# A change to a kernel

A Trainium2 kernel in raw Bass. Each change is traced through the code before it is run; then its result is given, and at the end why.

## The inputs

From the reference program:

~~~python
D_MODEL = 1024
BATCH = 1
SEQ = 256
DEPTH = 2
N_MIXERS = 4
HEAD_DIM = 64
N_HEADS = D_MODEL // HEAD_DIM
ROPE_THETA = 10000.0
RMS_EPS = 1e-6
NEG_INF = -1e30
ATTN_QBLOCK = 128
MOBA_BLOCK = 256
MOBA_TOPK = 3
MOBA_QCHUNK = 32
MLA_HEADS = N_HEADS
MLA_Q_LORA = 3 * D_MODEL // 8
MLA_KV_LORA = D_MODEL // 4
MLA_NOPE = HEAD_DIM
MLA_ROPE = HEAD_DIM // 2
MLA_V = HEAD_DIM
DIL_GROUPS = ((128, 1), (512, 4), (2048, 16))
DIL_HEADS = N_HEADS
DIL_BLOCK = 128
SB_HEADS = N_HEADS
SB_QBLOCK = 128
D_FF = ((8 * D_MODEL // 3 + 255) // 256) * 256
CONV_WIDTH = 3
CHUNK = 64
N_MIXERS_2 = 2
POOL_WINDOWS = (2, 4, 8, 16)
POOL_GROUPS = len(POOL_WINDOWS)
POOL_GW = D_MODEL // POOL_GROUPS
N_HEADS_2 = 16
HEAD_DIM_2 = D_MODEL // N_HEADS_2
LEFT_CHUNKS = 8
BAND_CHUNKS = LEFT_CHUNKS + 1
BAND = BAND_CHUNKS * CHUNK
REL_CLIP = 256
D_FF_2 = 2816
CONV_W = 3
N_A = (DEPTH + 1) // 2
N_B = DEPTH // 2
EPS = 1e-6
_drawn_inputs = setup_inputs
def setup_inputs(seed=0):
    out = dict(first_inputs(seed))
    for name, value in second_inputs(seed + 1).items():
        if name != "x":
            out[name + "_2"] = value
    return out
def setup_inputs(seed=0):
    import zlib
    import numpy as np
    out = dict(_drawn_inputs(seed))
    spreads = {}
    factors = {'norm_mix': 4.531,
     'b_q_norm': 8.0,
     'b_kv_norm': 8.0,
     'ffn_conv_b': 3.134,
     'mix_norm_2': 3.622,
     'ffn_norm_2': 3.356,
     'pool_b_2': 2.757,
     'attn_q_norm_2': 8.0,
     'attn_k_norm_2': 8.0,
     'attn_rel_bias_2': 5.712,
     'ffn_conv_b_2': 4.837}
    for name, (base, spread) in spreads.items():
        noise = np.random.default_rng([zlib.crc32(name.encode()), seed]).standard_normal(out[name].shape)
        drawn = base * np.exp(spread * noise) if base else spread * noise
        out[name] = jnp.asarray(drawn.astype(out[name].dtype))
    for name, factor in factors.items():
        out[name] = (out[name] * factor).astype(out[name].dtype)
    return out
~~~

## The kernel

This version passes the check below. Parts that the changes do not touch are left out, as marked.

~~~python
from contextlib import ExitStack
import numpy as np
import concourse.bass as bass
from concourse import mybir
F32 = mybir.dt.float32
F32R = mybir.dt.float32r
I32 = mybir.dt.int32
ALU = mybir.AluOpType
ACT = mybir.ActivationFunctionType
AX_X = mybir.AxisListType.X
S, D, KD = 256, 1024, 8
NF = 22
NG = 4
UNIT = 2048
RAW, RING = 3, 5
LOOK = 2
EPS = 1e-6
MAGIC = 1597463007.0
VECS = [("norm_mix", 16), ("norm_ffn", 16), ("norm_final", 8), ("mix_norm_2", 16), ("ffn_norm_2", 16),
        ("pool_b", 8), ("pool_scale", 8), ("b_q_norm", 3), ("b_kv_norm", 2), ("q_norm", 1), ("k_norm", 1),
        ("conv_w", 4 * 3 * NF), ("conv_b", 4 * NF)]
VEC_AT, VEC_N = {}, 0
# ... lines 23 to 25 left out
CONSTS = [("ident", 128), ("cos0", 128), ("sin0", 128), ("cos1", 64), ("sin1", 64), ("mask0", 384),
          ("mask3", 384)]
CON_AT, CON_N = {}, 0
# ... lines 29 to 33 left out
    def qkv(name):
        unit = lambda part, g: plan.append((name, part * 4 + g, KD, 256))
        for g in range(4):
            for part in (1, 0, 2):
                unit(part, g)
    def out(name):
        for m in range(4):
            plan.append((name, m, KD, 256))
    def ffn(layer):
        for i in range(11):
            plan.append((f"gate{layer}", i, KD, 256))
            plan.append((f"up{layer}", i, KD, 256))
        for m in range(4):
            for c, nk in enumerate((8, 8, 6)):
                plan.append((f"down{layer}_{c}", m, nk, 256))
# ... lines 49 to 65 left out
class Engine:
    def __init__(self, name, sem):
        self.name, self.sem, self.n, self.queue, self.seen = name, sem, 0, [], {}
    def wait(self, *tokens):
        for t in tokens:
            if t is None:
                continue
            sem, value = t
            if self.seen.get(id(sem), 0) < value:
                self.seen[id(sem)] = value
                self.queue.append(lambda e, sem=sem, value=value: e.wait_ge(sem, value))
    def do(self, fn, *tokens):
        self.wait(*tokens)
        self.n += 1
        self.queue.append(lambda e: fn(e).then_inc(self.sem, 1))
        return (self.sem, self.n)
    def quiet(self, fn, *tokens):
        self.wait(*tokens)
        self.queue.append(fn)
    def now(self):
        return (self.sem, self.n)
    def play(self, e):
        for fn in self.queue:
            fn(e)
def build(nc, dram, out):
    plan = unit_plan()
    with ExitStack() as ctx:
        def sb(name, shape, dt=F32, stack=ctx):
            return stack.enter_context(nc.sbuf_tensor(name, shape, dt))
        def sem(name):
            return ctx.enter_context(nc.semaphore(name))
        PE = Engine("pe", sem("s_pe"))
        AC = Engine("act", sem("s_act"))
        DV = Engine("dve", sem("s_dve"))
        PO = Engine("pool", sem("s_pool"))
        SP = Engine("sp", sem("s_sp"))
# ... lines 102 to 156 left out
        bank = [ctx.enter_context(nc.psum_tensor(f"bank{i}", [128, 512], F32)) for i in range(4)]
        SB = ctx.enter_context(nc.psum_tensor("SB", [128, 2, 512], F32))
        TB = ctx.enter_context(nc.psum_tensor("TB", [128, 2, 512], F32))
        def cst(name):
            n = dict(CONSTS)[name]
            return con[:, CON_AT[name]:CON_AT[name] + n]
        def vcol(name, i):
            return vec[:, VEC_AT[name] + i:VEC_AT[name] + i + 1]
# ... lines 165 to 171 left out
        def load_unit():
            n = stream["dma"]
            if n >= len(plan):
                return
            name, i, nk, w = plan[n]
            SP.wait(lo_t.get(n - RAW))
            SP.quiet(lambda e: e.dma_start(raw[n % RAW][:, 0:nk * w], dram[name][i]).then_inc(s_raw[n % RAW], 16))
            stream["dma"] += 1
        def raw_here(n):
            return (s_raw[n % RAW], 16 * (n // RAW + 1))
        def split_hi():
            n = stream["hi"]
            if n >= len(plan) or (n >= RING and n - RING not in used):
                return False
            _, _, nk, w = plan[n]
            hi_t[n] = AC.do(lambda e: e.activation(whi[n % RING][:, 0:nk * w], raw[n % RAW][:, 0:nk * w], ACT.Copy),
                            raw_here(n), used.get(n - RING))
            stream["hi"] += 1
            return True
        def split_lo():
            n = stream["lo"]
            if n >= stream["hi"]:
                return
            _, _, nk, w = plan[n]
            lo_t[n] = DV.do(lambda e: e.tensor_tensor(wlo[n % RING][:, 0:nk * w], raw[n % RAW][:, 0:nk * w],
                                                      whi[n % RING][:, 0:nk * w].bitcast(F32), ALU.subtract),
                            hi_t[n], raw_here(n), used.get(n - RING))
            stream["lo"] += 1
            load_unit()
        def ahead(n):
            if lazy["on"]:
                ready(n)
                lazy["n"] = n
                return
            while stream["hi"] < n + LOOK + 2 and split_hi():
                if stream["hi"] > 1:
                    split_lo()
            while stream["lo"] < min(stream["hi"], n + LOOK + 1):
                split_lo()
        lazy = {"on": False, "n": 0}
        def catch_up():
            if stream["hi"] < lazy["n"] + LOOK + 2:
                split_hi()
            if stream["lo"] < min(stream["hi"], lazy["n"] + LOOK + 1):
                split_lo()
        def ready(n):
            while stream["lo"] <= n:
                if stream["hi"] <= stream["lo"]:
                    assert split_hi()
                split_lo()
        def unit(n):
            _, _, nk, w = plan[n]
            r = n % RING
            return (whi[r][:, 0:nk * w].rearrange("p (k n) -> p k n", k=nk),
                    wlo[r][:, 0:nk * w].rearrange("p (k n) -> p k n", k=nk))
        at = {"unit": 0}
        def next_unit():
            at["unit"] += 1
            return at["unit"] - 1
        free = [[] for _ in range(4)]
        turn = {"n": 0}
        held = set()
        def take():
            while True:
                b = turn["n"] % 4
                turn["n"] += 1
                if b not in held:
                    return b
        def hold():
            b = take()
            held.add(b)
            return b
        def three(po, ah, al, bh, bl, start, stop, tokens=(), done=False):
            PE.quiet(lambda e: e.matmul(po, ah, bh, start=start, stop=False, skip_group_check=True), *tokens)
            PE.quiet(lambda e: e.matmul(po, ah, bl, start=False, stop=False, skip_group_check=True))
            last = lambda e: e.matmul(po, al, bh, start=False, stop=stop, skip_group_check=True)
            if done:
                return PE.do(last)
            PE.quiet(last)
        def tensorT(n, b, k0, k1, ch_t, act_h, act_l, first, last, kk=0, mt=2):
            wh, wl = unit(n)
            po = bank[b][:, :].rearrange("p (m s) -> p m s", m=2)
            tok = None
            for k in range(k0, k1):
                for m in range(mt):
                    end = last and k == k1 - 1
                    waits = [hi_t[n], lo_t[n], *ch_t(k + kk)] + (free[b] if first and k == k0 and m == 0 else [])
                    tok = three(po[:, m, :], wh[:, k, m * 128:(m + 1) * 128], wl[:, k, m * 128:(m + 1) * 128],
                                act_h[:, k + kk, :], act_l[:, k + kk, :],
# ... lines 261 to 265 left out
        def split_x_hi(k, gain, gi):
            g = vcol(gain, gi) if isinstance(gain, str) else gain[:, gi:gi + 1]
            a = AC.do(lambda e: e.activation(xh[:, k, :], xT[:, k, :], ACT.Copy, scale=g), x_t[k], t_vec, PE.now())
            def low():
                d = DV.do(lambda e: e.scalar_tensor_tensor(out=xl[:, k, :], in0=xT[:, k, :], scalar=g,
                                                           in1=xh[:, k, :].bitcast(F32), op0=ALU.mult,
                                                           op1=ALU.subtract), a)
                xs_t[k] = [a, d]
            return low
        def split_x(k, gain, gi):
            split_x_hi(k, gain, gi)()
# ... lines 277 to 286 left out
            def add():
                ss_t["t"] = sq_free["t"] = DV.do(
                    lambda e: e.tensor_tensor(ssum[:, :, :], ssum[:, :, :], dst[:, :, :], ALU.add), a, ss_t["t"])
# ... lines 290 to 292 left out
        def scaled_squares(c):
            dst = ssum2 if c == 0 else sq2
            for m in range(2):
                a = AC.do(lambda e, m=m: e.activation(dst[:, m, :], xT[:, 2 * c + m, :], ACT.Square,
                                                      scale=vcol("norm_final", 2 * c + m)), x_t[2 * c + m],
                          ss2["sq"], t_vec)
            ss2["t"] = a if c == 0 else DV.do(lambda e: e.tensor_tensor(ssum2[:, :, :], ssum2[:, :, :], sq2[:, :, :],
                                                                        ALU.add), a, ss2["t"])
            ss2["sq"] = ss2["t"] if c else None
        def rsqrt(v, y, t, tok):
            tok = DV.do(lambda e: e.tensor_scalar(t.bitcast(I32), v.bitcast(I32), 1, None,
                                                  ALU.logical_shift_right), tok)
            tok = DV.do(lambda e: e.tensor_scalar(y.bitcast(I32), t.bitcast(I32), -1.0, MAGIC, ALU.mult,
                                                  ALU.add), tok)
            for _ in range(3):
                tok = DV.do(lambda e: e.scalar_tensor_tensor(out=t, in0=y, scalar=-0.5, in1=v, op0=ALU.mult,
                                                             op1=ALU.mult), tok)
                tok = DV.do(lambda e: e.tensor_tensor(t, t, y, ALU.mult), tok)
                tok = DV.do(lambda e: e.scalar_tensor_tensor(out=y, in0=t, scalar=1.5, in1=y, op0=ALU.add,
                                                             op1=ALU.mult), tok)
            return tok
# ... lines 314 to 316 left out
        def token_sums(src, dst, tok):
            for h in range(2):
                for c in range(2):
                    fn = lambda e, h=h, c=c: e.matmul(dst[:, h:h + 1], src[:, c, h * 128:(h + 1) * 128],
                                                      ones[:, 0:1], start=(h == 0 and c == 0), stop=(c == 1),
                                                      skip_group_check=True)
                    if h == 1 and c == 1:
                        return PE.do(fn)
                    PE.quiet(fn, tok, t_ones, *s_free["t"])
        def rms_col():
            m = token_sums(ssum, SB[:, 0, :], ss_t["t"])
            v = DV.do(lambda e: e.tensor_scalar(rv, SB[:, 0, 0:2], 1.0 / D, EPS, ALU.mult, ALU.add), m, AC.now(),
                      PE.now())
            s_free["t"] = [v]
            r_t["col"] = rsqrt(rv, rcol, rt, v)
        def rms_row(col=None, row=None, q=0):
            col = rcol if col is None else col
            row = rb if row is None else row
            for h in range(2):
                t = DV.do(lambda e, h=h: e.tensor_scalar(dg[:, h, :], ident, col[:, h:h + 1], None, ALU.mult),
                          r_t["col"], t_con, PE.now())
            PE.quiet(lambda e: e.matmul(TB[:, q, 0:128], ones[:, :], dg[:, 0, :], start=True, stop=True,
                                        skip_group_check=True), t, *tb_free["t"])
            m = PE.do(lambda e: e.matmul(TB[:, q, 128:256], ones[:, :], dg[:, 1, :], start=True, stop=True,
                                         skip_group_check=True))
            r_t["row"] = DV.do(lambda e: e.tensor_copy(row[:, :], TB[:, q, 0:256]), m)
            tb_free["t"] = [r_t["row"]]
        def residual(b, c, tok, gain=None, gi=0, sums=True):
            r = DV.do(lambda e: e.tensor_tensor(xT[:, 2 * c:2 * c + 2, :].rearrange("p k s -> p (k s)"),
                                                bank[b][:, :], xT[:, 2 * c:2 * c + 2, :].rearrange("p k s -> p (k s)"),
                                                ALU.add), tok, *xs_t[2 * c], *xs_t[2 * c + 1], AC.now())
            free[b] = [r]
            x_t[2 * c] = x_t[2 * c + 1] = r
            if sums:
# ... lines 351 to 356 left out
        def ffn(layer, func, next_gain, next_gi, sums=True):
# ... lines 358 to 365 left out
            def evacuate(i, bg, bu, tg, tu, top):
# ... lines 367 to 370 left out
                d0 = DV.do(lambda e: e.tensor_tensor(g[:, :, 2:S + 2], pg, rbb, ALU.mult), tg, r_t["row"], pads,
                           conv_read.get(i - 2))
                free[bg] = [d0]
                rest = late.pop(0)() if late else None
                a0 = AC.do(lambda e: e.activation(ct[:, 0, :], g[:, 0, 0:S], ACT.Identity, scale=cw(0, 2 * i),
                                                  bias=cb(2 * i)), d0)
                a1 = AC.do(lambda e: e.activation(ct[:, 1, :], g[:, 1, 0:S], ACT.Identity, scale=cw(0, 2 * i + 1),
                                                  bias=cb(2 * i + 1)), d0)
                if rest:
# ... lines 380 to 386 left out
                d1 = DV.do(lambda e: e.tensor_tensor(ub[:, :, :], pu, rbb, ALU.mult), tu)
                free[bu] = [d1]
                for tap in (1, 2):
                    for m, a in ((0, a0), (1, a1)):
# ... lines 391 to 402 left out
                def finish():
                    d3 = DV.do(lambda e: e.tensor_tensor(hb[:, :, :], ct[:, :, :], ub[:, :, :], ALU.mult), a2, d1,
                               hs_t[2 * i - 1][0])
                    tk = {}
                    def high():
                        tk["a"] = AC.do(lambda e: e.activation(hh[:, 2 * i:2 * i + 2, :], hb[:, :, :], ACT.Copy), d3)
                    def low():
                        d4 = DV.do(lambda e: e.tensor_tensor(hl[:, 2 * i:2 * i + 2, :], hb[:, :, :],
                                                             hh[:, 2 * i:2 * i + 2, :].bitcast(F32), ALU.subtract),
                                   tk["a"])
                        hs_t[2 * i] = hs_t[2 * i + 1] = [tk["a"], d4]
                    return high, low
# ... lines 415 to 450 left out
        def natural(n, banks, act_h, act_l, act_t, halves=None):
# ... lines 452 to 454 left out
            for h in (range(2) if halves is None else halves):
# ... lines 456 to 458 left out
                for k in range(nk):
                    waits = [hi_t[n], lo_t[n], *act_t(k)] + (free[b] if k == 0 and new else [])
                    sl = slice(h * 128, (h + 1) * 128)
                    tok = three(po, act_h[:, k, sl], act_l[:, k, sl], wh[:, k, :], wl[:, k, :],
# ... lines 463 to 465 left out
        def stat(i, j):
            return small[:, 3 + i, 4 * (j % 3):4 * (j % 3) + 4]
# ... lines 468 to 471 left out
        v_t = {}
        def scores(j, heads, scale, mask, m_t):
            sc, mxs, nms, lsum = scs[j % 3], stat(0, j), stat(1, j), stat(2, j)
            for a, (q, k, toks) in enumerate(heads):
                PE.quiet(lambda e, a=a, q=q, k=k: e.matmul(SB[:, a, 0:128], q[:, 0:128], k[:, 0:128], start=True,
                                                           stop=True, skip_group_check=True), *toks, *s_free["t"])
                m = PE.do(lambda e, a=a, q=q, k=k: e.matmul(SB[:, a, 128:384], q[:, 128:256], k[:, 0:256],
                                                            start=True, stop=True, skip_group_check=True))
            d = DV.do(lambda e: e.scalar_tensor_tensor(out=sc[:, :, :], in0=SB[:, :, 0:384], scalar=scale, in1=mask,
                                                       op0=ALU.mult, op1=ALU.add), m, *m_t, *sc_free[j % 3])
            s_free["t"] = [d]
            d1 = DV.do(lambda e: e.tensor_reduce(mxs[:, 0:2], sc[:, :, 0:128], AX_X, ALU.max), d)
            d2 = DV.do(lambda e: e.tensor_reduce(mxs[:, 2:4], sc[:, :, 128:384], AX_X, ALU.max), d)
            d3 = DV.do(lambda e: e.tensor_scalar(nms, mxs, -1.0, None, ALU.mult), d1, d2)
            for a in range(2):
                for h, sl in ((0, slice(0, 128)), (1, slice(128, 384))):
                    x = AC.do(lambda e, a=a, h=h, sl=sl: e.activation(
                        sc[:, a, sl], sc[:, a, sl], ACT.Exp, bias=nms[:, 2 * h + a:2 * h + a + 1],
                        accum_out=lsum[:, 2 * h + a:2 * h + a + 1]), d3)
            p_t[j] = x
        def normalize(j):
            sc, lsum, linv = scs[j % 3], stat(2, j), stat(3, j)
            d = DV.do(lambda e: e.reciprocal(linv, lsum), p_t[j])
            for a in range(2):
                for h, sl in ((0, slice(0, 128)), (1, slice(128, 384))):
                    x = DV.do(lambda e, a=a, h=h, sl=sl: e.tensor_scalar(
                        sc[:, a, sl], sc[:, a, sl], linv[:, 2 * h + a:2 * h + a + 1], None, ALU.mult), d)
            p_t[j] = x
        def transposes(j):
            sc = scs[j % 3]
            for a in range(2):
                for c in range(3):
                    m = PE.do(lambda e, a=a, c=c: e.transpose(TB[:, a, c * 128:(c + 1) * 128],
                                                              sc[:, a, c * 128:(c + 1) * 128], ident),
                              p_t[j], *tb_free["t"])
            sc_free[j % 3] = [m]
            x = AC.do(lambda e: e.activation(pt[:, :, :], TB[:, :, 0:384], ACT.Copy), m, *pt_free["t"])
            tb_free["t"] = [x]
            pt_t[j] = x
        def values(j):
            b = take()
            for a in range(2):
                o = slice(64 * a, 64 * a + 64)
                col = slice((2 * j + a) * 64, (2 * j + a) * 64 + 64)
                PE.quiet(lambda e, a=a, o=o, col=col: e.matmul(bank[b][o, 0:128], vv[:, 0, col], pt[:, a, 0:128],
                                                               start=True, stop=True, skip_group_check=True),
                         pt_t[j], *v_t[j // 2], *free[b])
                PE.quiet(lambda e, a=a, o=o, col=col: e.matmul(bank[b][o, 128:256], vv[:, 0, col], pt[:, a, 128:256],
                                                               start=True, stop=False, skip_group_check=True))
# ... lines 521 to 523 left out
            pt_free["t"] = [m]
            a_ = AC.do(lambda e: e.activation(oh[:, j, :], bank[b][:, 0:256], ACT.Copy), m)
            d_ = DV.do(lambda e: e.tensor_tensor(ol[:, j, :], bank[b][:, 0:256], oh[:, j, :].bitcast(F32),
                                                 ALU.subtract), a_)
            free[b] = [a_, d_]
            o_t[j] = [a_, d_]
        def project_out(gain, gi, sums=True):
            n0, n1_ = next_unit(), next_unit()
            bb = [None, None]
            st = {}
            ow = lambda k: o_t[k]
            def piece(ks):
                def run():
                    for k in ks:
                        if k == 0:
                            ahead(n0)
                            ahead(n1_)
                            st["b"] = (hold(), hold())
                        b0, b1 = st["b"]
                        st["t0"] = tensorT(n0, b0, k, k + 1, ow, oh, ol, k == 0, k == KD - 1)
                        st["t1"] = tensorT(n1_, b1, k, k + 1, ow, oh, ol, k == 0, k == KD - 1)
                return run
            def finish():
                used[n0] = used[n1_] = st["t1"]
                held.clear()
                ready(n0 + 5)
                for c in (2, 3):
                    n = next_unit()
                    b = take()
                    t = used[n] = tensorT(n, b, 0, KD, ow, oh, ol, True, True)
                    if c == 2:
                        residual(st["b"][0], 0, st["t1"], gain, gi, sums)
                        residual(st["b"][1], 1, st["t1"], gain, gi, sums)
                    residual(b, c, t, gain, gi, sums)
            return (lambda ks: piece(ks)()), finish
        def heads_mixer(kind, gain, gi):
            last = {}
            rc = {}
            def begin():
                rms_col()
                if kind == 0:
                    for h in range(2):
                        for nm, c in (("cos0", 0), ("sin0", 1)):
                            rc["t"] = DV.do(lambda e, h=h, nm=nm, c=c: e.tensor_scalar(
                                crs[:, c, h, :], cst(nm)[:, h * 64:(h + 1) * 64], rcol[:, h:h + 1], None, ALU.mult),
                                r_t["col"], t_con)
            def group(g):
                ns, st = {}, {}
                def half(part, h):
                    def run():
                        if h == 0:
                            ns[part] = next_unit()
                        n = ns[part]
                        if h == 0:
                            ahead(n)
                            st[part] = hold()
                        st[part, h] = natural(n, [st[part]], xh, xl, lambda k: xs_t[k], halves=[h])[0]
                        if h == 1:
                            used[n] = st[part, 1]
                            held.discard(st[part])
                            if g == 0 and part == 1:
                                begin()
                            evacuate(part)
                    return run
                def evacuate(part):
                    b, t = st[part], st[part, 1]
                    if part == 2:
                        for h in range(2):
                            a = AC.do(lambda e, h=h: e.activation(vv[:, h, g * 256:(g + 1) * 256],
                                                                  bank[b][:, h * 256:(h + 1) * 256], ACT.Copy,
                                                                  scale=rcol[:, h:h + 1]), t, r_t["col"])
                        free[b] = [a]
                        v_t[g] = [a]
                        return
                    dst = n1 if part == 0 else n2
                    flat = dst[:, :, 0:256]
                    if kind == 0:
                        tmp = rtmp
                        ps = bank[b][:, :].rearrange("p (t h d) -> p t h d", t=2, h=4)
                        fl = flat.rearrange("p t (h d) -> p t h d", h=4)
                        tm = tmp[:, :, 0:256].rearrange("p t (h d) -> p t h d", h=4)
                        wide = lambda c, lo, n: crs[:, c, :, lo:lo + n].unsqueeze(2).to_broadcast([128, 2, 4, n])
                        for q in range(2):
                            src = slice(32 - 32 * q, 64 - 32 * q)
                            d1 = DV.do(lambda e, q=q, src=src: e.tensor_tensor(
                                tm[:, :, :, 32 * q:32 * q + 32], ps[:, :, :, src], wide(1, 32 * q, 32), ALU.mult),
                                t, rc["t"], last.get("tmp"))
                        for h in range(2):
                            d0 = DV.do(lambda e, h=h: e.tensor_tensor(
                                fl[:, h], ps[:, h], crs[:, 0, h, :].unsqueeze(1).to_broadcast([128, 4, 64]),
                                ALU.mult), t, rc["t"], last.get(part))
                        free[b] = [d0, d1]
                        d = DV.do(lambda e: e.tensor_tensor(flat, flat, tmp[:, :, 0:256], ALU.add), d0, d1)
                        last["tmp"] = d
                        st["n", part] = d
                    else:
                        for h in range(2):
                            a = AC.do(lambda e, h=h: e.activation(flat[:, h, :], bank[b][:, h * 256:(h + 1) * 256],
                                                                  ACT.Copy, scale=rcol[:, h:h + 1]),
                                      t, r_t["col"], last.get(part))
                        free[b] = [a]
                        x = AC.do(lambda e: e.activation(rtmp[:, :, 0:256], flat, ACT.Square), a, last.get("tmp"))
                        ss = small[:, 7, 0:8]
                        vs = small[:, 8, 0:8]
                        ys = small[:, 9 + part, 0:8]
                        tt = small[:, 11, 0:8]
                        d = DV.do(lambda e: e.tensor_reduce(
                            ss.rearrange("p (t h) -> p t h", t=2),
                            rtmp[:, :, 0:256].rearrange("p t (h d) -> p t h d", h=4), AX_X, ALU.add), x)
                        last["tmp"] = d
                        d = DV.do(lambda e: e.tensor_scalar(vs, ss, 1.0 / 64, EPS, ALU.mult, ALU.add), d)
                        d = rsqrt(vs, ys, tt, d)
                        for h in range(2):
                            f4 = flat[:, h, :].rearrange("p (h d) -> p h d", h=4)
                            st["n", part] = DV.do(lambda e, h=h, f4=f4: e.tensor_tensor(
                                f4, f4, ys[:, 4 * h:4 * h + 4].unsqueeze(2).to_broadcast([128, 4, 64]), ALU.mult), d)
                def turn_over(part):
                    def run():
                        src = n1 if part == 0 else n2
                        dst = (qT if part == 0 else kT)[g % 2]
                        b = take()
                        for c in range(2):
                            for h in range(2):
                                m = PE.do(lambda e, c=c, h=h: e.transpose(
                                    bank[b][:, c * 256 + h * 128:c * 256 + (h + 1) * 128],
                                    src[:, h, c * 128:(c + 1) * 128], ident), st["n", part], t_con, *free[b])
                        last[part] = m
                        kw = {"scale": vcol("q_norm" if part == 0 else "k_norm", 0)} if kind == 3 else {}
                        a = AC.do(lambda e: e.activation(dst[:, :, :].rearrange("p c s -> p (c s)"), bank[b][:, :],
                                                         ACT.Copy, **kw), m, PE.now())
                        free[b] = [a]
                        tt_t[g, part] = a
                    return run
                def bias():
                    if kind == 3:
                        load = (s_bias[0], 16 * (g + 1))
                        SP.wait(bw_free["t"], bm_t.get(g - 1))
                        SP.quiet(lambda e: e.dma_start(bw[0][:, :, :], dram["bias"][g]).then_inc(s_bias[0], 16))
                        m3 = cst("mask3")
                        p0 = PO.do(lambda e: e.tensor_tensor(
                            bm[g % 2][:, :, 0:128], bw[0][:, :, 128:256],
                            m3[:, 0:128].unsqueeze(1).to_broadcast([128, 4, 128]), ALU.add),
                            load, t_con, sc_read[g - 2] if g >= 2 else None)
                        p1 = PO.do(lambda e: e.tensor_tensor(
                            bm[g % 2][:, :, 128:384], bw[0][:, :, :],
                            m3[:, 128:384].unsqueeze(1).to_broadcast([128, 4, 256]), ALU.add))
                        bm_t[g] = p1
                return half, turn_over, bias
            tt_t, bm_t, sc_read = {}, {}, {}
            bw_free = {"t": PE.now()}
            def pair_heads(j):
                g, c = j // 2, j % 2
                tk = [tt_t[g, 0], tt_t[g, 1]]
                return [(qT[g % 2][64 * a:64 * a + 64, c, :], kT[g % 2][64 * a:64 * a + 64, c, :], tk)
                        for a in range(2)]
            def mask_of(j):
                if kind == 0:
                    return cst("mask0").unsqueeze(1).to_broadcast([128, 2, 384]), [t_con]
                g, c = j // 2, j % 2
                return bm[g % 2][:, 2 * c:2 * c + 2, :], [bm_t[g]]
            groups = [group(g) for g in range(NG)]
            half, turn_over, bias = groups[0]
            bias()
            for p in (half(1, 0), half(1, 1), half(0, 0), half(0, 1), half(2, 0), turn_over(1), half(2, 1),
                      groups[1][0](1, 0)):
                p()
            def slots_of(g):
                turn_q = groups[g][1](0)
                if g == 3:
                    return [[turn_q], [groups[3][0](2, 1)], [], []]
                half, turn_over, bias = groups[g + 1]
                bias()
                after = groups[g + 2][0](1, 0) if g < 2 else half(2, 0)
                v = [half(2, 0)], [turn_over(1), half(2, 1)]
                if g == 2:
                    v = [], [turn_over(1)]
                return [[half(1, 1), turn_q], [half(0, 0)], [], [], [half(0, 1)], *v, [after]]
            sc_free[0] = sc_free[1] = sc_free[2] = [PE.now()]
            weave(slots_of, pair_heads, 0.125, mask_of, gain, gi, sc_read)
        def weave(slots_of, pair_heads, scale, mask_of, gain, gi, sc_read):
            def run(pieces):
                for p in pieces:
                    p()
            def step(j, slots):
                if j >= 1:
                    normalize(j - 1)
                run(slots[0])
                if j >= 2:
                    transposes(j - 2)
                scores(j, pair_heads(j), scale, *mask_of(j))
                run(slots[1])
                catch_up()
                if j >= 2:
                    values(j - 2)
                run(slots[2])
                catch_up()
                run(slots[3])
            lazy["on"], lazy["n"] = True, at["unit"] - 1
            for g in range(3):
                slots = slots_of(g)
                step(2 * g, slots[0:4])
                step(2 * g + 1, slots[4:])
                sc_read[g] = DV.now()
            slots = slots_of(3)
            step(6, slots)
            wo, finish = project_out(gain, gi)
            step(7, [[], [lambda: wo([0, 1])], [lambda: wo([2, 3])], [lambda: wo([4])]])
            normalize(7)
            transposes(6)
            wo([5])
            values(6)
            transposes(7)
            catch_up()
            wo([6])
            values(7)
            wo([7])
            lazy["on"] = False
            finish()
        def latent_mixer(gain, gi):
            tcol = small[:, 12, 0:4]
            c_t = {}
            banks_of = {}
            ns = [next_unit() for _ in range(3)]
            ahead(ns[0])
            for i, n in enumerate(ns):
                ahead(n)
                w = plan[n][3]
                b = take()
                t = used[n] = natural(n, [b], xh, xl, lambda k: xs_t[k])[-1]
                if i == 0:
                    rms_col()
                for h in range(2):
                    a = AC.do(lambda e, h=h, b=b, i=i, w=w: e.activation(
                        cc[:, h, i * 256:i * 256 + w], bank[b][:, h * 256:h * 256 + w], ACT.Copy,
                        scale=rcol[:, h:h + 1]), t, r_t["col"])
                free[b] = [a]
                c_t[i] = a
                if i:
                    latent_chunks(c_t[i - 1], (0, 1) if i == 1 else (2, 3))
            latent_chunks(c_t[2], (4,))
            lv, ly, lt = small[:, 13, 0:4], small[:, 14, 0:4], small[:, 15, 0:4]
            for h in range(2):
                AC.do(lambda e, h=h: e.activation(n1[:, 0, 0:384], cc[:, h, 0:384], ACT.Square,
                                                  accum_out=tcol[:, h:h + 1]), c_t[2], AC.now())
                a = AC.do(lambda e, h=h: e.activation(n1[:, 1, 0:256], cc[:, h, 384:640], ACT.Square,
                                                      accum_out=tcol[:, 2 + h:3 + h]), AC.now())
            d = DV.do(lambda e: e.tensor_scalar(lv[:, 0:2], tcol[:, 0:2], 1.0 / 384, EPS, ALU.mult, ALU.add), a)
            d = DV.do(lambda e: e.tensor_scalar(lv[:, 2:4], tcol[:, 2:4], 1.0 / 256, EPS, ALU.mult, ALU.add), a)
            l_t = rsqrt(lv, ly, lt, d)
            cs, sn = (cst(x).rearrange("p (t d) -> p t d", t=2) for x in ("cos1", "sin1"))
            krs = cc[:, :, 640:672]
            d = DV.do(lambda e: e.tensor_tensor(kr[:, :, :], krs, cs, ALU.mult), c_t[2], t_con)
            tmp = rtmp[:, :, 0:32]
            d1 = DV.do(lambda e: e.tensor_tensor(tmp[:, :, 0:16], krs[:, :, 16:32], sn[:, :, 0:16], ALU.mult))
            d1 = DV.do(lambda e: e.tensor_tensor(tmp[:, :, 16:32], krs[:, :, 0:16], sn[:, :, 16:32], ALU.mult))
            kr_t = DV.do(lambda e: e.tensor_tensor(kr[:, :, :], kr[:, :, :], tmp, ALU.add), d, d1)
            kr_p = PO
            last = {}
            tt_t = {}
            def group(g):
                st = {}
                def q_half(h):
                    def run():
                        if h == 0:
                            st["nq"] = next_unit()
                            ahead(st["nq"])
                        b = take()
                        nq = st["nq"]
                        t = natural(nq, [b, b], ch, cl, lambda k: cs_t[k], halves=[h])[0]
                        if h == 1:
                            used[nq] = t
                        a = AC.do(lambda e: e.activation(n1[:, h, :], bank[b][:, 0:384], ACT.Copy,
                                                         scale=ly[:, h:h + 1]), t, l_t, last.get("q"))
                        free[b] = [a]
                        if h == 1:
                            nr = n1[:, :, :].rearrange("p t (h d) -> p t h d", h=4)[:, :, :, 64:96]
                            tm = rtmp[:, :, 0:128].rearrange("p t (h d) -> p t h d", h=4)
                            wide = lambda x, lo, n: x[:, :, lo:lo + n].unsqueeze(2).to_broadcast([128, 2, 4, n])
                            d1 = DV.do(lambda e: e.tensor_tensor(tm[:, :, :, 0:16], nr[:, :, :, 16:32],
                                                                 wide(sn, 0, 16), ALU.mult), a, DV.now())
                            d1 = DV.do(lambda e: e.tensor_tensor(tm[:, :, :, 16:32], nr[:, :, :, 0:16],
                                                                 wide(sn, 16, 16), ALU.mult))
                            for tt in range(2):
                                d0 = DV.do(lambda e, tt=tt: e.tensor_tensor(
                                    nr[:, tt], nr[:, tt], cs[:, tt, :].unsqueeze(1).to_broadcast([128, 4, 32]),
                                    ALU.mult), d1)
                            for tt in range(2):
                                d = DV.do(lambda e, tt=tt: e.tensor_tensor(nr[:, tt], nr[:, tt], tm[:, tt],
                                                                           ALU.add), d0, d1)
                            st["q"] = d
                    return run
                def kv_half(h):
                    def run():
                        if h == 0:
                            st["nkv"] = next_unit()
                            ahead(st["nkv"])
                        b = take()
                        nkv = st["nkv"]
                        t = natural(nkv, [b, b], ch[:, 3:5, :], cl[:, 3:5, :], lambda k: cs_t[3 + k], halves=[h])[0]
                        if h == 1:
                            used[nkv] = t
                        pv = bank[b][:, :].rearrange("p (h d) -> p h d", h=4)
                        k4 = n2[:, h, :].rearrange("p (h d) -> p h d", h=4)
                        d = DV.do(lambda e: e.tensor_scalar(k4[:, :, 0:64], pv[:, :, 0:64], ly[:, 2 + h:3 + h],
                                                            None, ALU.mult), t, l_t, last.get("k"))
                        a = AC.do(lambda e: e.activation(
                            vv[:, h, g * 256:(g + 1) * 256].rearrange("p (h d) -> p h d", h=4), pv[:, :, 64:128],
                            ACT.Copy, scale=ly[:, 2 + h:3 + h]), t, l_t, d)
                        free[b] = [a]
                        p = PO.do(lambda e: e.tensor_copy(k4[:, :, 64:96],
                                                          kr[:, h, :].unsqueeze(1).to_broadcast([128, 4, 32])),
                                  kr_t, last.get("k"))
                        st["k", h] = [d, p]
                        v_t[g] = [a]
                    return run
                def turn_over(part, c):
                    def run():
                        src = n1 if part == 0 else n2
                        dst = (qM if part == 0 else kM)[g % 2]
                        b = take()
                        toks = [st["q"]] if part == 0 else st["k", 0] + st["k", 1]
                        for a_ in range(2):
                            for h in range(2):
                                hd = 2 * c + a_
                                m = PE.do(lambda e, a_=a_, h=h, hd=hd: e.transpose(
                                    bank[b][0:96, a_ * 256 + h * 128:a_ * 256 + (h + 1) * 128],
                                    src[:, h, hd * 96:(hd + 1) * 96], ident), *toks, t_con, *free[b])
                        last["q" if part == 0 else "k"] = m
                        flat = dst[:, 2 * c:2 * c + 2, :].rearrange("p c s -> p (c s)")
                        if part == 0:
                            a = AC.do(lambda e: e.activation(flat, bank[b][0:96, :], ACT.Copy), m, PE.now())
                        else:
                            a = DV.do(lambda e: e.tensor_copy(flat, bank[b][0:96, :]), m, PE.now())
                        free[b] = [a]
                        tt_t[g, part, c] = a
                    return run
                return q_half, kv_half, turn_over
            def pair_heads(j):
                g, c = j // 2, j % 2
                tk = [tt_t[g, 0, c], tt_t[g, 1, c]]
                return [(qM[g % 2][:, 2 * c + a, :], kM[g % 2][:, 2 * c + a, :], tk) for a in range(2)]
            mask_of = lambda j: (cst("mask0").unsqueeze(1).to_broadcast([128, 2, 384]), [t_con])
            groups = [group(g) for g in range(NG)]
            q, kv, turn = groups[0]
            for p in (q(0), q(1), kv(0), kv(1), turn(0, 0), turn(1, 0), turn(0, 1), turn(1, 1), groups[1][0](0)):
                p()
            def slots_of(g):
                if g == 3:
                    return [[], [], [], []]
                q, kv, turn = groups[g + 1]
                after = [groups[g + 2][0](0)] if g < 2 else []
                return [[q(1)], [kv(0)], [], [],
                        [kv(1)], [turn(0, 0), turn(0, 1)], [turn(1, 0)], [turn(1, 1), *after]]
            weave(slots_of, pair_heads, 96 ** -0.5, mask_of, gain, gi, {})
        cs_t = {}
        def latent_chunks(tok, chunks):
            for c in chunks:
                b = take()
                for h in range(2):
                    m = PE.do(lambda e, h=h, c=c, b=b: e.transpose(bank[b][:, h * 128:(h + 1) * 128],
                                                                   cc[:, h, c * 128:(c + 1) * 128], ident),
                              tok, t_con, *free[b])
                g = vcol("b_q_norm", c) if c < 3 else vcol("b_kv_norm", c - 3)
                a = AC.do(lambda e, c=c, b=b, g=g: e.activation(ch[:, c, :], bank[b][:, 0:256], ACT.Copy, scale=g), m)
                d = DV.do(lambda e, c=c, b=b, g=g: e.scalar_tensor_tensor(
                    out=cl[:, c, :], in0=bank[b][:, 0:256], scalar=g, in1=ch[:, c, :].bitcast(F32), op0=ALU.mult,
                    op1=ALU.subtract), a)
                free[b] = [a, d]
                cs_t[c] = [a, d]
        gg, bs = small[:, 7, 0:8], small[:, 8, 0:8]
        def pool_gains():
            v = lambda name: vec[:, VEC_AT[name]:VEC_AT[name] + 8]
            DV.do(lambda e: e.tensor_tensor(gg, v("norm_final"), v("mix_norm_2"), ALU.mult), t_vec)
            t = DV.do(lambda e: e.tensor_tensor(bs, v("pool_b"), v("pool_scale"), ALU.mult))
            AC.wait(t)
            SP.wait(PE.now(), AC.now(), DV.now(), PO.now())
            SP.quiet(lambda e: e.dma_start(wins[:, :, :], dram["win"]).then_inc(s_win, 16))
        def pool_mixer(next_gain, next_gi):
            n = next_unit()
            wh, wl = unit(n)
            done_t = {}
            def product(g):
                b = take()
                for k in (2 * g, 2 * g + 1):
                    for h in range(2):
                        sl = slice(h * 128, (h + 1) * 128)
                        t = three(bank[b][:, h * 256:(h + 1) * 256], xh[:, k, sl], xl[:, k, sl], wh[:, k, :],
                                  wl[:, k, :], start=(k == 2 * g and h == 0), stop=(k == 2 * g + 1),
                                  tokens=[hi_t[n], lo_t[n], *xs_t[k], *free[b]],
                                  done=(k == 2 * g + 1 and h == 1))
                done_t[g] = (b, t)
            product(0)
            product(1)
            t1 = token_sums(ssum, SB[:, 0, :], ss_t["t"])
            t2 = token_sums(ssum2, SB[:, 1, :], ss2["t"])
            product(2)
            product(3)
            used[n] = done_t[3][1]
            va, ra, ta = small[:, 4, 0:4], small[:, 5, 0:4], small[:, 6, 0:4]
            d = DV.do(lambda e: e.tensor_scalar(va[:, 0:2], SB[:, 0, 0:2], 1.0 / D, EPS, ALU.mult, ALU.add), t1)
            d2 = DV.do(lambda e: e.tensor_scalar(va[:, 2:4], SB[:, 1, 0:2], 1.0 / D, None, ALU.mult), t2)
            s_free["t"] = [d, d2]
            d = DV.do(lambda e: e.scalar_tensor_tensor(out=va[:, 2:4], in0=va[:, 0:2], scalar=EPS, in1=va[:, 2:4],
                                                       op0=ALU.mult, op1=ALU.add), d, d2)
            r_t["col"] = rsqrt(va, ra, ta, d)
            rms_row(ra, rb, 0)
            z_t = {}
            for g in range(NG):
                b, t = done_t[g]
                for h in range(2):
                    z_t[g] = AC.do(lambda e, g=g, h=h, b=b: e.activation(
                        zz[:, h, g * 256:(g + 1) * 256], bank[b][:, h * 256:(h + 1) * 256], ACT.Copy,
                        scale=ra[:, 2 + h:3 + h]), t, r_t["col"], PE.now())
                free[b] = [z_t[g]]
            t_win = (s_win, 16)
            for g in range(NG):
                b = take()
                for m in range(2):
                    ch_ = slice(g * 256 + m * 128, g * 256 + (m + 1) * 128)
                    PE.quiet(lambda e, g=g, m=m, b=b, ch_=ch_: e.matmul(
                        bank[b][:, m * 256:(m + 1) * 256], zz[:, 0, ch_], wins[:, g, 0:256], start=(m == 0),
                        stop=False, skip_group_check=True), z_t[g], t_win, *free[b])
                    t = PE.do(lambda e, g=g, m=m, b=b, ch_=ch_: e.matmul(
                        bank[b][:, m * 256 + 128:(m + 1) * 256], zz[:, 1, ch_], wins[:, g, 256:384], start=False,
                        stop=True, skip_group_check=True))
                done_t[g] = (b, t)
            row_t, x0_t = r_t["row"], {}
            rbb = rb[:, :].unsqueeze(1).to_broadcast([128, 2, S])
            for g in range(NG):
                E = DV if g < 2 else PO
                x0_t[g] = E.do(lambda e, g=g: e.tensor_tensor(xT[:, 2 * g:2 * g + 2, :], xT[:, 2 * g:2 * g + 2, :],
                                                              rbb, ALU.mult), row_t, *xs_t[2 * g],
                               *xs_t[2 * g + 1], ss_t["t"], ss2["t"])
            for k in range(KD):
                x_t[k] = DV.do(lambda e, k=k: e.tensor_scalar(xT[:, k, :], xT[:, k, :], vcol("norm_final", k),
                                                              bs[:, k:k + 1], ALU.mult, ALU.add), x0_t[k // 2])
            def join(g):
                b, t = done_t[g]
                for m, k in ((0, 2 * g), (1, 2 * g + 1)):
                    x_t[k] = DV.do(lambda e, k=k, m=m, b=b: e.scalar_tensor_tensor(
                        out=xT[:, k, :], in0=bank[b][:, m * 256:(m + 1) * 256], scalar=vcol("pool_scale", k),
                        in1=xT[:, k, :], op0=ALU.mult, op1=ALU.add), t, x_t[k])
                free[b] = [x_t[2 * g + 1]]
            for g in range(NG):
                join(g)
                lows = [split_x_hi(k, next_gain, next_gi + k) for k in (2 * g, 2 * g + 1)]
                add = squares(g, later=True)
                if g:
                    behind()
                behind = lambda lows=lows, add=add: [fn() for fn in (*lows, add)]
            behind()
        load_unit()
        SP.quiet(lambda e: e.dma_start(xT[:, 4:8, :], dram["x"][:, 4:8, :]).then_inc(s_x2, 16))
        load_unit()
        load_unit()
        SP.quiet(lambda e: e.dma_start(con[:, :], dram["con"]).then_inc(s_con, 16))
        for k in range(KD):
            x_t[k] = t_x if k < 4 else t_x2
        for k in range(4):
            split_x(k, "norm_mix", k)
        ready(0)
        for k in range(4, KD):
            split_x(k, "norm_mix", k)
        ready(1)
        for c in range(4):
            squares(c)
        heads_mixer(0, "norm_ffn", 0)
        ffn(0, ACT.Gelu, "norm_mix", 8)
        latent_mixer("norm_ffn", 8)
        pool_gains()
        ffn(1, ACT.Gelu, gg, 0, sums=2)
        pool_mixer("ffn_norm_2", 0)
        ffn(2, ACT.Silu, "mix_norm_2", 8)
        heads_mixer(3, "ffn_norm_2", 8)
        ffn(3, ACT.Silu, None, 0)
        SP.wait(*x_t)
        SP.quiet(lambda e: e.dma_start(out, xT[:, :, :]).then_inc(s_out, 16))
        SP.quiet(lambda e: e.wait_ge(s_out, 16))
        block = ctx.enter_context(nc.Block())
        @block.sync
        def _(e):
            SP.play(e)
        @block.scalar
        def _(e):
            AC.play(e)
        @block.vector
        def _(e):
            DV.play(e)
        @block.gpsimd
        def _(e):
            PO.play(e)
        @block.tensor
        def _(e):
            PE.play(e)
def lay_units(w, cols, nk=None):
    k, n = w.shape
    v = w.reshape(k // 128, 128, n // cols, cols)
    return np.ascontiguousarray(v.transpose(2, 1, 0, 3)).reshape(n // cols, 128, k // 128 * cols)
def chan(v):
    return np.ascontiguousarray(v.reshape(-1, 128).T)
def constants():
    def rope(dim):
        inv = np.float32(10000.0) ** (-np.arange(0, dim, 2, dtype=np.float32) / np.float32(dim))
        ang = np.arange(S, dtype=np.float32)[:, None] * inv[None, :].astype(np.float32)
        c, s = np.cos(ang).astype(np.float32), np.sin(ang).astype(np.float32)
        lay = lambda a: a.reshape(2, 128, dim).transpose(1, 0, 2).reshape(128, 2 * dim)
        return lay(np.concatenate([c, c], 1)), lay(np.concatenate([-s, s], 1))
# ... lines 1031 to 1040 left out
def windows():
    src, dst = np.arange(S)[:, None], np.arange(S)[None, :]
    both = []
    for w in (2, 4, 8, 16):
        a = np.where((src <= dst) & (src > dst - w), 1.0 / np.minimum(dst + 1, w), 0.0) - np.eye(S)
        both.append(np.concatenate([a[0:128], a[128:256, 128:256]], 1))
    return np.ascontiguousarray(np.stack(both, 1), dtype=np.float32)
def kernel(**inputs):
# ... lines 1049 to 1083 left out
    dram = {k: nc.dram_tensor(f"in_{k}", v.shape, mybir.dt.from_np(v.dtype), kind="ExternalInput").ap()
            for k, v in a.items()}
    out = nc.dram_tensor("out_0", (128, KD, S), F32, kind="ExternalOutput").ap()
# ... lines 1087 to 1091 left out
~~~

## The check

Each version is built for the chip and then run in the instruction-level simulator with its race detector on. The run must end, and the outputs must be finite and agree with the reference within bounds. A version can fail by a data race, a semaphore race, a deadlock, NaN or inf, wrong values, a read of memory that it has not written, or a refusal by the build. The simulator fills memory that was never written with NaN and refuses most reads of bytes that still belong to an earlier tile.

## Change 1, to the kernel above

~~~diff
--- before.py
+++ after.py
@@ -707,9 +707,9 @@
             def step(j, slots):
                 if j >= 1:
                     normalize(j - 1)
-                run(slots[0])
                 if j >= 2:
                     transposes(j - 2)
+                run(slots[0])
                 scores(j, pair_heads(j), scale, *mask_of(j))
                 run(slots[1])
                 catch_up()
@@ -828,8 +828,8 @@
                                                             None, ALU.mult), t, l_t, last.get("k"))
                         a = AC.do(lambda e: e.activation(
                             vv[:, h, g * 256:(g + 1) * 256].rearrange("p (h d) -> p h d", h=4), pv[:, :, 64:128],
-                            ACT.Copy, scale=ly[:, 2 + h:3 + h]), t, l_t, d)
-                        free[b] = [a]
+                            ACT.Copy, scale=ly[:, 2 + h:3 + h]), t, l_t)
+                        free[b] = [a, d]
                         p = PO.do(lambda e: e.tensor_copy(k4[:, :, 64:96],
                                                           kr[:, h, :].unsqueeze(1).to_broadcast([128, 4, 32])),
                                   kr_t, last.get("k"))
~~~

### Trace

1. Diff, hunk by hunk.
 - Hunk 1, `step`: `transposes(j - 2)` is issued before `run(slots[0])` instead of after. It touches `TB` (two banks), `pt`, `scs[j % 3]`, `tb_free`, `pt_free` and `sc_free`.
 - Hunk 2a, `kv_half`: the ScalarE copy into `vv` loses token `d` and keeps `t, l_t`. It touches `bank[b]` and `vv`.
 - Hunk 2b: `free[b]` becomes `[a, d]` instead of `[a]`.

2. Hunk 1, the producers. `transposes(j-2)` needs `p_t[j-2]`.
 - For j=2 that is the last token of `normalize(0)`, issued in step 1. For j=7 it is `normalize(5)`, issued in step 6. The token always exists one step earlier, so no forward wait arises.
 - The ScalarE copy into `pt` waits for `*pt_free["t"]`, set by `values(j-3)` in step j-1. At j=2 no `values` has run in this weave. At j=3 the token is that of `values(0)`, issued in step 2. `values(j-2)` still follows later in the same step.

3. Hunk 1: can the moved PE work deadlock or disturb the slots?
 - PE now holds six transposes ahead of, for example, `q(1)` (latent mixer, even steps) or `half(1, 1), turn_q` (heads mixer).
 - Those transposes wait on VectorE work recorded a whole step earlier, and on `tb_free`, a ScalarE copy recorded earlier. Neither depends on slot work recorded afterwards, so there is no cycle.
 - `transposes` never calls `take()`, so the bank sequence and `held` are unchanged. No slot piece printed uses `TB`, and `begin()` with `rms_col` runs only for g=0, before the weave.
 - `PE.now()` in `turn_over` still names PE instructions already recorded. `sc_free[(j-2) % 3]` is used by `scores(j+1)`, after both orders. Hunk 1 closes.

4. Hunk 2b: is the bank released correctly? The next user of bank b waits for `*free[b]`, now both `a` and `d`, since `a` no longer implies `d`. A PE write therefore cannot overtake either reader. That part closes.

5. Hunk 2a, SBUF side: did `d` guard `vv`?
 - `d` writes `k4[:, :, 0:64]` of `n2`; `a` writes columns `g*256..` of `vv`. They are disjoint buffers.
 - Older readers of `vv` include PE matmuls of the previous mixer. PE matmuls complete in program order, so `t` covers them. `ly` is covered by `l_t`. Nothing is lost in SBUF.

6. Hunk 2a, PSUM side: are the two reads of `bank[b]` still ordered?
 - First trip, g=0, h=0: `natural` fills `bank[b]` and returns `t`.
 - VectorE: `e.tensor_scalar(k4[:, :, 0:64], pv[:, :, 0:64], ...)` with `t, l_t, last.get("k")`, where the last is None.
 - ScalarE: `e.activation(..., pv[:, :, 64:128], ACT.Copy, ...)` with `t, l_t`.
 - `pv` is `bank[b]` viewed as [128, 4, 128]. The reads take columns 0–63 and 64–127 of each 128: disjoint words, but one 2 KiB bank and all 128 partitions, hence all four quadrants.

7. Could something else order them?
 - `d` is recorded before `a` and waits on no token from `a`. ScalarE after `a`'s waits has seen PE's `t` and VectorE's `l_t`; `l_t` is the `rsqrt` end, before `kr` and before `d`.
 - `Engine.wait` adds nothing beyond the named tokens. The instructions run on different queues, each started by the same `t`. Neither waits for the other.
 - The last half, g=3, h=1, has the same pair. `last["k"]` puts no edge between `d` and `a`. All eight halves therefore contain the pair.

8. Does reading against reading count? The Trainium skill's PSUM page says two engines on one bank × quadrant at once raise `PSUM_COLLISION`, reads against reads included, even at disjoint columns, and that colliding readers mostly get wrong data. It says the hardware neither arbitrates nor stalls. The removed `d` was the edge that kept the two apart.
 - Other printed two-reader spots retain an edge: `values` gives `d_` the token `a_`, and `latent_chunks` gives its VectorE read the token `a`. Neither closes the pair in `kv_half`.

9. Left-out lines: `natural`, `values` and `tensorT` are partly left out; none of them can insert an edge between `d` and `a`, which are printed whole.

10. Weighing. Hunk 1 is a legal reordering, and hunk 2b protects the bank against the next PE write. Hunk 2a leaves ScalarE and VectorE reading the same PSUM bank and quadrants with no order between them, first met in `kv(0)` of the latent mixer and repeated in every half. No deadlock, stale read or value error precedes it. The forecast is a PSUM bank conflict, reported as a data race; the remaining doubt is whether the detector counts two reads.

Verdict before the run: it fails with a data race (chance of passing: 7 in 100).

### Result

The version failed with a data race.

~~~text
PsumBankConflict: PSUM bank conflict (core 0): DVE READ(bank2) and the earlier Activation READ(bank2) both use PSUM bank 2, partitions 0-31, and nothing orders them: the earlier instruction is Activation instruction #220 and engine DVE is only synchronized with Activation instructions through #219.
Prior Instruction I-862 : ACT Activation wait:S[s_pe]>=225 out=[dt.float32@vv_set:[[2048, 128], [1, 256]]] in=[dt.float32@bank2_set+64:[[512, 128], [128, 4], [1, 64]], 0, dt.float32@small_set+226:[[256, 128], [1, 1]], 0] func=ActivationFunctionType.Copy  update:S[s_act]++1
Current Instruction I-2591 : DVE TensorScalarPtr wait:S[s_pe]>=225 out=[dt.float32@n2_set:[[768, 128], [96, 4], [1, 64]]] in=[dt.float32@bank2_set:[[512, 128], [128, 4], [1, 64]], dt.float32@small_set+226:[[256, 128], [1, 1]]] op0=AluOpType.mult reverse0=False op1=AluOpType.bypass reverse1=False apply_transpose=False is_tensor_scalar_addr=False is_scalar_tensor_tensor=False is_tensor_tensor_scan=False negate_second_output=False  update:S[s_dve]++1
~~~

## Trying a fix

Step 6 found this fault. DVE I-2591 is `d` and Activation #220 is `a`, both reading bank2 after `s_pe>=225`; `small_set+226` and unshifted `vv_set` give h=0, g=0. A repair must supply one edge; `d` waiting for `a` keeps `a` free of `d`.

~~~diff
--- before.py
+++ after.py
@@ -825,9 +825,9 @@
                         pv = bank[b][:, :].rearrange("p (h d) -> p h d", h=4)
                         k4 = n2[:, h, :].rearrange("p (h d) -> p h d", h=4)
-                        d = DV.do(lambda e: e.tensor_scalar(k4[:, :, 0:64], pv[:, :, 0:64], ly[:, 2 + h:3 + h],
-                                                            None, ALU.mult), t, l_t, last.get("k"))
                         a = AC.do(lambda e: e.activation(
                             vv[:, h, g * 256:(g + 1) * 256].rearrange("p (h d) -> p h d", h=4), pv[:, :, 64:128],
                             ACT.Copy, scale=ly[:, 2 + h:3 + h]), t, l_t)
+                        d = DV.do(lambda e: e.tensor_scalar(k4[:, :, 0:64], pv[:, :, 0:64], ly[:, 2 + h:3 + h],
+                                                            None, ALU.mult), t, l_t, last.get("k"), a)
                         free[b] = [a, d]
                         p = PO.do(lambda e: e.tensor_copy(k4[:, :, 64:96],
~~~

With `a` recorded first and named by `d`, VectorE reads the bank only after ScalarE has finished, in all eight halves. `a` waits only on earlier tokens, so the reversed edge closes no cycle. `free[b] = [a, d]` still holds back the next PE write. The remaining risk is that some ScalarE access relied silently on the old wait for `d`, or that moving `transposes` hides a second fault. No printed line shows either, so a pass is likely. Chance of passing: 92 in 100.

The patched version passed the check.

The pass shows that the race detector found no unordered pair of accesses in the patched version, which was not run on a chip. The patch cures the fault: it keeps `a` free of `d` and orders the two reads, whose overlap the rule forbids. "must supply one edge" is too narrow: reads issued by one engine need none. Hunk 1 passed alongside the patch, not alone.

## Why change 1 failed

The deciding rule, from the Trainium skill's PSUM page, is that two engines may not access one bank × quadrant at once, reads against reads and disjoint columns included. Before the change `a` waited for `t, l_t, d`, which protected the pair. Moving `d` into `free[b]` guards only the bank's next user. On a chip overlapping reads raise `PSUM_COLLISION` and mostly return wrong data; this kernel on a chip is not run.

The trace in hindsight. Step 7 decided it, with the rule in step 8.

Step 3 is false where it calls `tb_free` "a ScalarE copy recorded earlier" without exception: `rms_row` sets `tb_free["t"] = [r_t["row"]]`, a VectorE `tensor_copy`, and printed `pool_mixer` calls it. The first transposes of a weave may meet that token. It was recorded earlier too, so no cycle follows.

The doubt in step 10, whether the detector counts two reads, is settled: it does.

To carry over. When a change drops a token between PSUM accesses of two engines, reads included, check whether both use one bank × quadrant and whether another wait still orders them: disjoint columns alone do not make them safe, and listing both in the bank's release does not order them against each other.
